# A change to a kernel

A Trainium2 kernel in raw Bass. Each change is traced through the code before it is run; then its result is given, and at the end why.

## The inputs

From the reference program:

~~~python
D_MODEL = 1024
BATCH = 1
SEQ = 512
DEPTH = 2
GRID_W = 64
CTX_LEN = 256
N_MIXERS = 2
HEAD_DIM = 64
N_Q_HEADS = D_MODEL // HEAD_DIM
N_KV_HEADS = N_Q_HEADS // 4
GQA_GROUP = N_Q_HEADS // N_KV_HEADS
Q_DIM = N_Q_HEADS * HEAD_DIM
KV_DIM = N_KV_HEADS * HEAD_DIM
WINDOW = 128
ATTN_BLOCK = 128
ROPE_THETA = 10000.0
ROPE_AXIS_DIM = HEAD_DIM // 2
CONV_WIDTH = 3
D_FF_DENSE = 2816
N_EXPERTS = 8
TOP_K = 2
D_FF_EXPERT = 3584
MOE_BLOCK = 128
LN_EPS = 1e-5
MASK_VALUE = -1e30
DEEPNORM_ALPHA = (2 * DEPTH) ** 0.25
DEEPNORM_BETA = (8 * DEPTH) ** -0.25
N_ATTN_LAYERS = (DEPTH + N_MIXERS - 1) // N_MIXERS
N_CONV_LAYERS = DEPTH // N_MIXERS
N_DENSE_LAYERS = (DEPTH + 1) // 2
N_MOE_LAYERS = DEPTH // 2
kernel_name = 'hybrid_window_gqa_shortconv_moe_dit'
_drawn_inputs = setup_inputs
def setup_inputs(seed: int = 0) -> dict:
    key = jax.random.key(seed)
    ks = jax.random.split(key, 22)
    D = D_MODEL
    def nrm(k, shape, scale):
        return jax.random.normal(k, shape, jnp.float32) * scale
    return {
        'x': nrm(ks[0], (BATCH, SEQ, D), 1.0),
        'c': nrm(ks[1], (BATCH, D), 1.0),
        'ctx': nrm(ks[2], (BATCH, CTX_LEN, D), 1.0),
        'c_ctx': nrm(ks[3], (D,), 1.0),
        'w_mod': nrm(ks[4], (DEPTH, D, 6 * D), 0.5 * D ** -0.5),
        'b_mod': nrm(ks[5], (DEPTH, 6 * D), 0.01),
        'ln_g': 1.0 + nrm(ks[6], (DEPTH, 2, D), 0.02),
        'ln_b': nrm(ks[7], (DEPTH, 2, D), 0.02),
        'attn_w_qkv': nrm(ks[8], (N_ATTN_LAYERS, D, Q_DIM + 2 * KV_DIM), D ** -0.5),
        'attn_w_o': nrm(ks[9], (N_ATTN_LAYERS, Q_DIM, D), Q_DIM ** -0.5 * DEEPNORM_BETA),
        'attn_sink': nrm(ks[10], (N_ATTN_LAYERS, N_Q_HEADS), 0.5),
        'conv_w_in': nrm(ks[11], (N_CONV_LAYERS, D, 3 * D), D ** -0.5),
        'conv_w': nrm(ks[12], (N_CONV_LAYERS, CONV_WIDTH, D), CONV_WIDTH ** -0.5),
        'conv_w_out': nrm(ks[13], (N_CONV_LAYERS, D, D), D ** -0.5 * DEEPNORM_BETA),
        'ffn_w1': nrm(ks[14], (N_DENSE_LAYERS, D, D_FF_DENSE), D ** -0.5),
        'ffn_w3': nrm(ks[15], (N_DENSE_LAYERS, D, D_FF_DENSE), D ** -0.5),
        'ffn_w2': nrm(ks[16], (N_DENSE_LAYERS, D_FF_DENSE, D), D_FF_DENSE ** -0.5 * DEEPNORM_BETA),
        'moe_router': nrm(ks[17], (N_MOE_LAYERS, D, N_EXPERTS), D ** -0.5),
        'moe_w1': nrm(ks[18], (N_MOE_LAYERS, N_EXPERTS, D, D_FF_EXPERT), D ** -0.5),
        'moe_w3': nrm(ks[19], (N_MOE_LAYERS, N_EXPERTS, D, D_FF_EXPERT), D ** -0.5),
        'moe_w2': nrm(ks[20], (N_MOE_LAYERS, N_EXPERTS, D_FF_EXPERT, D), D_FF_EXPERT ** -0.5 * DEEPNORM_BETA),
    }
def setup_inputs(seed=0):
    import zlib
    import numpy as np
    out = dict(_drawn_inputs(seed))
    spreads = {}
    factors = {'ctx': 6.689, 'c_ctx': 3.238, 'b_mod': 6.411, 'attn_sink': 64.0}
    for name, (base, spread) in spreads.items():
        noise = np.random.default_rng([zlib.crc32(name.encode()), seed]).standard_normal(out[name].shape)
        drawn = base * np.exp(spread * noise) if base else spread * noise
        out[name] = __import__('jax').numpy.asarray(drawn.astype(out[name].dtype))
    for name, factor in factors.items():
        out[name] = (out[name] * factor).astype(out[name].dtype)
    return out
~~~

## The kernel

This version passes the check below. Parts that the changes do not touch are left out, as marked.

~~~python
from contextlib import ExitStack, contextmanager
import concourse.bass as bass
from concourse import mybir
F32 = mybir.dt.float32
F32R = mybir.dt.float32r
I32 = mybir.dt.int32
U32 = mybir.dt.uint32
ALU = mybir.AluOpType
ACT = mybir.ActivationFunctionType
AX = mybir.AxisListType
P = 128
D = 1024
KD = D // P
T = 512
CTX = 256
HD = 64
NH = 16
NKV = 4
FF = 2816
NE = 8
FE = 3584
UNIT = 2048
BLK = 128
NBLK = T // BLK
WIN = 3 * BLK
NKEY = CTX + WIN
FF_PARTS = (8, 6, 8)
GROUPS = FE // 512
CAP = 256
MAX_OVER = 2 * T // (CAP + 1)
N_ROWS = (NE + MAX_OVER) * CAP
ALPHA = 4 ** 0.25
EPS = 1e-5
SCALE = HD ** -0.5
MASKED = -1e30
DOWN6 = ([0, 1], [2, 3, 4], [5, 6, 7])
ATT_STEPS = 3 * NH
SEGMENTS = [
# ... lines 39 to 41 left out
N_PRE = sum(n * b for _, n, b in SEGMENTS)
SLOT = {2: (0, 1), 3: (0, 1, 2), 4: (0, 1, 2, 1)}
MOD_A = 8
MOD_E = 12
MOD_B = 4
N_MODB = 7
MOD_AT = {"dn0": 0, "up1": 1, "dn1": 2, "up2": 3, "dn2": 4, "conv": 5, "co": 6}
SM = {}
# ... lines 50 to 54 left out
N_SM = _o
RC = {"ones": (0, 128), "upper": (128, 256), "iota": (256, 264), "base": (264, 272)}
N_RC = 272
class Turns:
    def __init__(self):
        self.at, self.levels = {}, []
    def n(self, key):
        v = self.at.get(key, 0) + 1
        self.at[key] = v
        for i, per in self.levels:
            if per.get(key):
                v = i * per[key] + v
        return v
    def skip(self, key, k):
        self.at[key] = self.at.get(key, 0) + k
    def last(self, key):
        self.skip(key, -1)
        return self.n(key)
    @contextmanager
    def loop(self, eng, count, per, start=0):
        before = dict(self.at)
        with eng.Fori(start, start + count) if isinstance(count, int) else eng.Fori(0, count) as i:
            self.levels.append((i - start if start else i, per))
            yield i
            self.levels.pop()
        for key in set(per) | set(self.at):
            did = self.at.get(key, 0) - before.get(key, 0)
            assert did == per.get(key, 0), (key, did, per.get(key, 0))
            if isinstance(count, int):
                self.at[key] = before.get(key, 0) + count * did
def program(nc, small, xT_in, ctxT_in, rope, maskin, rconst, lnrow, w_mod, w_pre, w_moe, out):
    with ExitStack() as ctx:
        def sem(name):
            return ctx.enter_context(nc.semaphore(name))
        base = 16512
        limit = 229344
        cur = [base]
        def put(name, shape, dt, at=None):
            size = 4
            for s in shape[1:]:
                size *= s
            off = cur[0] if at is None else at
            t = nc.alloc_sbuf_tensor_at(name, shape, dt, offset=off)
            if at is None:
                cur[0] += size
                assert cur[0] <= limit, (name, cur[0])
            else:
                assert at + size <= limit, (name, at + size)
            return t
        RAW = [put(f"raw{i}", [P, UNIT], F32) for i in range(4)]
        o_hi = cur[0]
        HI = [put(f"hi{i}", [P, UNIT], F32R) for i in range(3)]
        o_lo = cur[0]
        LO = [put(f"lo{i}", [P, UNIT], F32R) for i in range(3)]
        o_xz = cur[0]
        XZ = put("xz", [P, KD, T], F32)
        o_ah = cur[0]
        AH = put("ah", [P, KD, T], F32R)
        o_al = cur[0]
        AL = put("al", [P, KD, T], F32R)
        SMALL = put("small", [P, N_SM], F32)
        MOD = put("mod", [P, 2, 2 * 48], F32)
        COEF = put("coef", [P, 4, 4, KD], F32)
        CG = put("cg", [P, KD], F32)
        SILC = put("silc", [P, KD, 2], F32)
        IDR = put("idr", [P, P], F32R)
        NRM = put("nrm", [P, NH], F32)
        NM = put("nm", [P, NH], F32)
        LSUM = put("lsum", [P, NH], F32)
        ES = put("es", [P, NH], F32)
        RS = put("rs", [P, NH], F32)
        NSINK = put("nsink", [P, NH], F32)
        CWG = put("cwg", [P, 3, 2], F32)
        cur[0] = (cur[0] + 31) // 32 * 32
        r2 = cur[0]
        Q = put("q", [P, KD, T], F32, r2)
        CX = put("cx", [P, KD, CTX], F32, r2)
        K = put("k", [P, 2, T + 2 * BLK], F32, r2 + 16384)
        VH = put("vh", [P, NBLK + 2, 256], F32R, r2 + 22528)
        VL = put("vl", [P, NBLK + 2, 256], F32R, r2 + 28672)
        KCH = put("kch", [P, 2, CTX], F32R, r2 + 34816)
        KCL = put("kcl", [P, 2, CTX], F32R, r2 + 36864)
        VCH = put("vch", [P, 2, 256], F32R, r2 + 38912)
        VCL = put("vcl", [P, 2, 256], F32R, r2 + 40960)
        MASK = put("mask", [P, NBLK, 2 * BLK], F32R, r2 + 43008)
        o = r2 + 47104
        CXH = put("cxh", [P, KD, CTX], F32R, o)
        CXL = put("cxl", [P, KD, CTX], F32R, o + 8192)
        COS = put("cos", [P, T], F32, o + 16384)
        SIN = put("sin", [P, T], F32, o + 18432)
        ROT = put("rot", [P, T], F32, o + 20480)
        MASKF = put("maskf", [P, NBLK, 2 * BLK], F32, o)
        QSH = put("qsh", [P, KD, BLK], F32R, o)
        QSL = put("qsl", [P, KD, BLK], F32R, o + 4096)
        KSH = put("ksh", [P, 2, WIN], F32R, o + 8192)
        KSL = put("ksl", [P, 2, WIN], F32R, o + 11264)
        VSH = put("vsh", [P, 3, 256], F32R, o + 14336)
        VSL = put("vsl", [P, 3, 256], F32R, o + 17408)
        PR = [put(f"pr{i}", [P, NKEY], F32, o + 20480 + 2560 * i) for i in range(3)]
        PTH = [put(f"pth{i}", [P, 5, 2, BLK], F32R, o_hi + 8192 + 5120 * i) for i in range(2)]
        PTL = [put(f"ptl{i}", [P, 5, 2, BLK], F32R, at) for i, at in enumerate((o_hi + 8192 + 10240, o_lo + 8192))]
        FH = put("fh", [P, KD, T], F32R, r2)
        FL = put("fl", [P, KD, T], F32R, r2 + 16384)
        SG = [put(f"sg{i}", [P, T], F32, r2 + 32768 + 2048 * i) for i in range(2)]
        CS = put("cs", [P, 2, T], F32, r2 + 32768)
        UP = put("up", [P, 2, T + 2], F32, r2 + 36864)
        YC = put("yc", [P, 2, T], F32, r2 + 40992)
        o = limit // 32 * 32 - 18432
        ZS = put("zs", [P, T], F32, o)
        QS = put("qs", [P, T], F32, o + 2048)
        M2 = put("m2", [P, T], F32, o + 4096)
        VAR = put("var", [P, T], F32, o + 6144)
        RSTD = put("rstd", [P, T], F32, o + 8192)
        SQ = [put(f"sq{i}", [P, T], F32, o + 10240 + 2048 * i) for i in range(2)]
        TMP = [put(f"tmp{i}", [P, T], F32, o + 14336 + 2048 * i) for i in range(2)]
        TM2 = put("tm2", [P, 2, T], F32, o + 14336)
        assert r2 + 47104 + 28672 <= limit and r2 + 45152 <= o
        HF = put("hf", [P, KD, T], F32, o_ah)
        HT = put("ht", [P, 4, D], F32, o_al)
        XTH = put("xth", [P, KD, CAP], F32R, o_xz)
        XTL = put("xtl", [P, KD, CAP], F32R, o_xz + 8192)
        XR = put("xr", [P, 4, D], F32, r2)
        RAW += [put(f"raw{i}", [P, UNIT], F32, r2 + 16384 + 8192 * (i - 4)) for i in (4, 5)]
        XG = put("xg", [P, 2, D], F32, r2 + 32768)
        HH = put("hh", [P, 2, 2, CAP], F32R, r2 + 40960)
        HL = put("hl", [P, 2, 2, CAP], F32R, r2 + 45056)
        SE = put("se", [P, 2, 2 * CAP], F32, r2 + 49152)
        HE = put("he", [P, 2, 2 * CAP], F32, r2 + 53248)
        RT = put("rt", [P, N_RC], F32, r2 + 45088)
        ZT = put("zt", [P, D], F32, r2 + 46176)
        MP = [put(f"mp{i}", [P, 512], F32, o_lo + 16384 + 2048 * i) for i in range(4)]
        MP += [put(f"mp{i}", [P, 512], F32, o_hi + 18432 + 2048 * (i - 4)) for i in (4, 5)]
        SILP = put("silp", [P, KD, 32], F32, o_hi + 16384)
        SEL = put("sel", [P, 2], F32, o_hi + 17408)
        MT = put("mt", [P, 4, 256], F32, r2 + 46176)
        MSB = put("msb", [P, 2 * MOD_B, 256], F32, r2 + 50272)
        o = r2 + 65536
        LG = put("lg", [P, 4, NE], F32, o + 1088)
        MX = put("mx", [P, 4, 8], F32, o + 1216)
        IX = put("ix", [P, 4, 8], U32, o + 1344)
        IXF = put("ixf", [P, 4, 2], F32, o + 1472)
        OH = put("oh", [P, 2, 4, NE], F32, o + 1504)
        MM = put("mm", [P, 4, NE], F32, o + 1760)
        DD = put("dd", [P, 4, 4], F32, o + 1888)
        PB = put("pb", [P, 4, NE], F32, o + 1952)
        PT1 = put("pt1", [P, 4, NE], F32, o + 2080)
        DF = put("df", [P, 2, 4], F32, o + 2208)
        RF = put("rf", [P, 16], F32, o + 2240)
        OV = put("ov", [P, 3, NE], F32, o + 2304)
        ADJ = put("adj", [P, NE], F32, o + 2400)
        YS = put("ys", [P, 2, D], F32, o_al)
        o = r2 + 68000 // 32 * 32
        DI = put("di", [P, 2, 4], U32, o)
        GA = put("ga", [P, 2, 4], F32, o + 32)
        RI = put("ri", [P, 16], I32, o + 64)
        assert o + 128 <= limit
        LNR = put("lnr", [P, 2, D], F32, base)
        G2R = put("g2r", [P, D], F32, base + 8192)
        DG = put("dg", [P, KD, P], F32, base + 12288)
        YG = [[put(f"yg{i}{c}", [P, D], F32, base + 16384 + 8192 * i + 4096 * c) for c in range(2)] for i in range(2)]
        ZF = [put(f"zf{i}", [P, D], F32, base + 32768 + 4096 * i) for i in range(4)]
        BST = put("bst", [P, 2, 6], F32, base + 49152)
        BAG = put("bag", [P, 4], F32, base + 49280)
        PS = ctx.enter_context(nc.psum_tensor("ps", [P, 8, 512], F32))
        xg_d = nc.dram_tensor("dispatched_x", [N_ROWS, D], F32).ap()
        yg_d = nc.dram_tensor("expert_y", [N_ROWS, D], F32).ap()
        small_in, xin, cxin, rope_in, mask_in, rc_in, lnr_in = map(sem, (
            "small_in", "x_in", "ctx_in", "rope_in", "mask_in", "routing_const_in", "lnrow_in"))
# ... lines 223 to 227 left out
        modw_in, pool_step, mod_sums = sem("w_mod_in"), sem("pool_step"), sem("mod_sums")
        mod_full, mrow_ready = sem("mod_full"), sem("mrow_ready")
        mod_free = sem("mod_free")
        silp_zero, sel_ready, alpha_done = sem("silp_zero"), sem("sel_ready"), sem("alpha_done")
        dve_step = sem("dve_step")
        silc_ready, idr_ready, pads_ready = map(sem, ("silc_ready", "idr_ready", "pads_ready"))
        xz_ready, hf_ready = sem("xz_ready"), sem("hf_ready")
        tmp_ready, ah_ready, al_ready = map(sem, ("tmp_ready", "ah_ready", "al_ready"))
        ctx_tmp, cxh_ready, cxl_ready = map(sem, ("ctx_tmp", "cxh_ready", "cxl_ready"))
# ... lines 237 to 262 left out
        def sm(name):
            a, b = SM[name]
            return SMALL[:, a:b]
# ... lines 266 to 274 left out
        def scores_view(b):
            return PS[:, 2 * b:2 * b + 2, :].rearrange("p b n -> p (b n)")[:, 512 - CTX:512 + WIN]
        def raw8(s):
            return RAW[s][:].rearrange("p (k n) -> p k n", k=KD)
        def modcol(layer, chunk):
            a = layer * 48 + chunk * 8
            return MOD[:, 0, a:a + 8]
        def ring_per(units):
            per = {}
            for r in SLOT[units]:
                for key in ("raw", "hs", "ud"):
                    per[(key, r)] = per.get((key, r), 0) + 1
            return per
        MOE_BODY = [(p, p % 3) for p in range(6)]
        PER_EXP_RING = {}
# ... lines 290 to 293 left out
        def times(per, n):
            return {k: v * n for k, v in per.items()}
        def plus_ahead(per):
            per = dict(per)
            for r, h in MOE_BODY[:2]:
                for key in (("raw", r), ("hs", h), ("ud", h)):
                    if key in per:
                        per[key] += 1
            return per
        def pt_view():
            return PS[:, 4:6, :].rearrange("p b n -> p (b n)")[:, 0:NKEY].rearrange("p (c n) -> p c n", n=BLK)
        def out_view(g, f):
            return PS[HD * f:HD * f + HD, 6 + g % 2, :].rearrange("p (j f n) -> p j f n", j=2, f=2)[:, :, f, :]
# ... lines 307 to 346 left out
                def link(ins):
                    ins.then_inc(dve_step, 1)
                    dve.wait_ge(dve_step, t.n("step"))
# ... lines 350 to 377 left out
        def attention_pe(pe, three):
            pe.wait_ge(idr_ready, 2)
            with pe.Fori(0, NBLK) as b:
                pe.wait_ge(kvl_ready, b + 1)
                for h in range(NH + 4):
                    if h < NH:
# ... lines 384 to 392 left out
                        pe.matmul(edge, IDR[:], MASK[:, bass.ds(b, 1), :].rearrange("p o (c n) -> p (o c) n", c=2),
                                  start=False, stop=True, skip_group_check=True).then_inc(s_full[f], 1)
                    if 2 <= h < NH + 2:
                        o = h - 2
# ... lines 397 to 420 left out
        def _(sp):
            t = Turns()
            sp.dma_start(SMALL[:], small).then_inc(small_in, 16)
            def load(slot, src):
                sp.wait_ge(raw_used[slot], t.n(("raw", slot)))
                sp.dma_start(RAW[slot][:], src).then_inc(raw_loaded[slot], 16)
            for u in range(MOD_A):
                load(u % 4, w_mod[u])
            sp.dma_start(MASKF[:], maskin).then_inc(mask_in, 16)
            sp.dma_start(CX[:], ctxT_in).then_inc(cxin, 16)
            load(0, w_pre[0])
            sp.dma_start(XZ[:], xT_in).then_inc(xin, 16)
            load(1, w_pre[1])
            sp.dma_start(COS[:], rope[:, 0:T]).then_inc(rope_in, 16)
            sp.dma_start(SIN[:], rope[:, T:2 * T]).then_inc(rope_in, 16)
            for e in range(MOD_E // 2):
                load(2, w_mod[MOD_A + 2 * e])
# ... lines 438 to 453 left out
            def unit(i):
                return w_moe[bass.ds(i, 1), :, :].rearrange("o p n -> (o p) n") if not isinstance(i, int) else w_moe[i]
            def group(first):
                for j in range(2, 8):
                    load(j % 6, unit(first + j))
            for j in range(4):
                load(j, unit(j))
            sp.wait_ge(routed, 1)
            sp.wait_ge(scattered, 16 * 8)
            for j in range(4, 8):
                load(j % 6, unit(j))
# ... lines 465 to 470 left out
            with sp.If(n_over > 0):
# ... lines 472 to 474 left out
                with t.loop(sp, n_over, per_x) as x:
# ... lines 476 to 478 left out
                    with t.loop(sp, GROUPS, per_g) as g:
                        group(e * (6 * GROUPS) + g * 6)
            sp.wait_ge(y_done, 1)
            sp.dma_start(LNR[:], lnrow.rearrange("p (a n) -> p a n", a=2)).then_inc(lnr_in, 16)
            outv = out[0].rearrange("(t p) d -> t p d", p=P)
            for i in range(4):
                sp.wait_ge(out_ready, i + 1) if i < 3 else sp.wait_ge(out_last, 1)
                sp.dma_start(outv[i], ZF[i][:]).then_inc(out_done, 16)
            sp.wait_ge(out_done, 64)
        @block.gpsimd
        def _(pool):
            pool.wait_ge(ol_ready, 4 * NBLK)
            pool.dma_start(RT[:], rconst).then_inc(rc_in, 16)
            pool.wait_ge(zero_ready, 1)
# ... lines 493 to 500 left out
            def fetch(u):
                pool.dma_start(RAW[3][:], w_mod[MOD_A + MOD_E + u]).then_inc(modw_in, 16)
# ... lines 503 to 530 left out
            def rows(buf, i):
                at = slice(i * CAP, (i + 1) * CAP) if isinstance(i, int) else bass.ds(i * CAP, CAP)
                return buf[at, :].rearrange("(s p) n -> p s n", p=P)
            def store(i, n):
                pool.wait_ge(ys_a, n + 1)
                pool.wait_ge(ys_b, n + 1)
                pool.sem_inc(pool_turn, 1)
                pool.dma_start(rows(yg_d, i), YS[:]).then_inc(y_out, 16)
                pool.wait_ge(y_out, n * 16)
                pool.sem_inc(ys_free, 1)
# ... lines 541 to 568 left out
        def _(act):
            t = Turns()
            def full_split(r, h):
                act.wait_ge(raw_loaded[r], t.n(("raw", r)) * 16)
                act.wait_ge(unit_done[h], t.n(("hs", h)))
                act.activation(HI[h][:], RAW[r][:], ACT.Copy).then_inc(hi_ready[h], 1)
            def done(h):
                act.wait_ge(unit_done[h], t.n(("ud", h)) + 1)
# ... lines 577 to 586 left out
            act.activation(SILC[:].rearrange("p k v -> p (k v)"), sm("cc"), ACT.Silu)
            act.wait_ge(silp_zero, 1)
            act.activation(SILP[:, :, 0:2], sm("cc").rearrange("p (k v) -> p k v", v=2), ACT.Silu).then_inc(silc_ready, 1)
            act.activation(IDR[:], ident, ACT.Copy).then_inc(idr_ready, 1)
            for p in range(MOD_A // 2):
                act.wait_ge(raw_used[2 * (p % 2) + 1], 2 + p // 2)
                act.activation(MP[p][:], PS[:, p, :], ACT.Copy).then_inc(mrow_ready, 1)
            def mod_part(e):
                act.wait_ge(raw_used[3], 4 + e)
                act.wait_ge(mod_full, 1)
                act.activation(MP[e][:], PS[:, 6, :], ACT.Copy).then_inc(mrow_ready, 1)
            act.wait_ge(mask_in, 16)
            act.activation(MASK[:], MASKF[:], ACT.Copy).then_inc(idr_ready, 1)
            cnt = {"tmp": 0}
            def to_hi(k):
                cnt["tmp"] += 1
                act.wait_ge(tmp_ready, cnt["tmp"])
                act.activation(AH[:, k, :], TMP[k % 2][:], ACT.Copy).then_inc(ah_ready, 1)
            def scale_x(stage, k):
                act.activation(XZ[:, k, :], XZ[:, k, :], ACT.Identity, bias=COEF[:, stage, 3, k:k + 1],
                               scale=COEF[:, stage, 2, k:k + 1]).then_inc(xz_ready, 1)
            act.wait_ge(idr_ready, 2)
            for k in range(KD):
                act.wait_ge(ctx_tmp, k + 1)
                act.activation(CXH[:, k, :], TMP[k % 2][:, 0:CTX], ACT.Copy).then_inc(cxh_ready, 1)
            for r in range(4):
                t.skip(("raw", r), 2)
            full_split(0, 0)
            for k in range(KD):
                to_hi(k)
            for k in range(KD):
                act.activation(XZ[:, k, :], XZ[:, k, :], ACT.Copy, scale=ALPHA).then_inc(alpha_done, 1)
            for r in (2, 3):
                t.skip(("raw", r), MOD_E // 2)
            def layer_norm(stage):
                act.wait_ge(stats_full, stage)
                act.activation(M2[:], PS[:, 6, :], ACT.Square).then_inc(m2_ready, 1)
                act.wait_ge(var_ready, stage)
                act.activation(RSTD[:], VAR[:], ACT.Sqrt).then_inc(sd_ready, 1)
            zc = [0]
            def square(k):
                zc[0] += 1
                act.wait_ge(z_ready, zc[0])
                act.activation(SQ[k % 2][:], XZ[:, k, :], ACT.Square).then_inc(sq_ready, 1)
            fl = {"n": 0}
            for name, count, units in SEGMENTS:
                svs = SLOT[units]
                ns = units
                if name[:2] == "up":
                    f0 = fl["n"]
                    act.preload_act_table(ACT.Silu)
                    with t.loop(act, count, ring_per(units)) as i:
                        for j, h in enumerate(svs):
# ... lines 640 to 645 left out
                            act.activation(FH[:, bass.ds(i * ns + j, 1), :].rearrange("p o n -> p (o n)"),
                                           TMP[b][:], ACT.Copy).then_inc(fh_ready, 1)
                    fl["n"] += count * ns
                    continue
                if name == "conv":
                    with t.loop(act, count, ring_per(units)) as i:
                        for j, h in enumerate(svs):
# ... lines 653 to 655 left out
                            if j == 0:
                                act.activation(CS[:], PS[:, 0:2, :], ACT.Copy).then_inc(cs_ready, 1)
                            elif j == 2:
                                act.wait_ge(yc_ready, i + 1)
                                act.activation(FH[:, bass.ds(i * 2, 2), :], TM2[:], ACT.Copy).then_inc(fh_ready, 1)
                    continue
                if name == "q":
# ... lines 663 to 670 left out
                for j, h in enumerate(svs):
# ... lines 672 to 675 left out
                    if name == "kv" and j == 0:
                        act.activation(KCH[:].rearrange("p a n -> p (a n)"), PS[:, 2, :], ACT.Copy).then_inc(kvh_ready, 1)
                        mod_part(0)
                    if name == "kv" and j == 1:
# ... lines 680 to 714 left out
            def expert_round(r):
# ... lines 716 to 734 left out
                act.wait_ge(ys_free, r)
                act.activation(YS[:, 0, :].rearrange("p (b n) -> p b n", b=2), PS[:, 4:6, :], ACT.Copy).then_inc(ys_a, 1)
            def ahead():
                for r, h in MOE_BODY[:2]:
                    full_split(r, h)
            def unused():
                for _, h in MOE_BODY[:2]:
                    t.skip(("ud", h), 1)
# ... lines 743 to 753 left out
            act.wait_ge(g2_full, 1)
            act.activation(G2R[:].rearrange("p (b n) -> p b n", b=2), PS[:, 0:2, :], ACT.Copy).then_inc(g2_ready, 1)
            for i in range(4):
                act.wait_ge(yg_in[i % 2], 32 * (i // 2 + 1))
                act.activation(ZF[i][:], YG[i % 2][0][:], ACT.Copy, scale=GA[:, 0, i:i + 1]).then_inc(z_part, 1)
                act.wait_ge(v_ready, i + 1)
                act.activation(BAG[:, 3:4], BAG[:, 2:3], ACT.Sqrt).then_inc(sdf_ready, 1)
        @block.vector
        def _(dve):
            t = Turns()
            def step(ins):
                ins.then_inc(dve_step, 1)
                dve.wait_ge(dve_step, t.n("step"))
            def split(r, h):
                dve.wait_ge(hi_ready[h], t.n(("hs", h)))
                dve.tensor_tensor(LO[h][:], RAW[r][:], HI[h][:].bitcast(F32), ALU.subtract).then_inc(raw_used[r], 1)
            def done(h):
                dve.wait_ge(unit_done[h], t.n(("ud", h)) + 1)
            mf = [1]
            def mod_batch(n):
                first = MOD_A + MOD_E + n * MOD_B
                cols_ = slice(2 * first, 2 * (first + MOD_B))
                dve.wait_ge(mod_full, t.n("mod"))
                dve.scalar_tensor_tensor(out=MOD[:, 0, cols_], in0=PS[:, 7, 0:2 * MOD_B], scalar=float(D),
                                         in1=bmod[:, 0, cols_], op0=ALU.mult, op1=ALU.add).then_inc(mod_free, 1)
                mf[0] += 1
            dve.memset(SILP[:], 0.0).then_inc(silp_zero, 1)
            dve.memset(K[:, :, 0:BLK], 0.0)
            dve.memset(K[:, :, BLK + T:], 0.0)
# ... lines 783 to 789 left out
            step(dve.tensor_tensor(SEL[:], ident[:, 0:2], ident[:, 32:34], ALU.add))
            step(dve.tensor_tensor(SEL[:], SEL[:], ident[:, 64:66], ALU.add))
            dve.tensor_tensor(SEL[:], SEL[:], ident[:, 96:98], ALU.add).then_inc(sel_ready, 1)
            dve.wait_ge(mod_full, t.n("mod"))
            dve.tensor_tensor(MOD[:, :, 0:2 * MOD_A], PS[:, 7, 0:4 * MOD_A].rearrange("p (t v) -> p v t", v=2),
                              bmod[:, :, 0:2 * MOD_A], ALU.add).then_inc(mod_free, 1)
            mf[0] += 1
            dve.wait_ge(mod_free, mf[0])
            dve.tensor_scalar(COEF[:, 0, 0, :], modcol(0, 1), 1.0, None, ALU.add)
            step(dve.tensor_scalar(CG[:], MOD[:, 1, 8:16], 1.0, None, ALU.add))
            dve.wait_ge(cxin, 16)
            for k in range(KD):
                if k >= 2:
                    dve.wait_ge(cxl_ready, k - 1)
                dve.tensor_scalar(TMP[k % 2][:, 0:CTX], CX[:, k, :], CG[:, k:k + 1], MOD[:, 1, k:k + 1],
                                  ALU.mult, ALU.add).then_inc(ctx_tmp, 1)
                dve.wait_ge(ctx_tmp, k + 1)
                dve.wait_ge(cxh_ready, k + 1)
                dve.tensor_tensor(CXL[:, k, :], TMP[k % 2][:, 0:CTX], CXH[:, k, :].bitcast(F32),
                                  ALU.subtract).then_inc(cxl_ready, 1)
            nt = [0]
            def modulate(stage, shift, n_of):
                for k in range(KD):
                    n_of(k)
                    nt[0] += 1
                    if nl[0]:
                        dve.wait_ge(al_ready, nl[0])
                    dve.tensor_scalar(TMP[k % 2][:], XZ[:, k, :], COEF[:, stage, 0, k:k + 1], shift[:, k:k + 1],
                                      ALU.mult, ALU.add).then_inc(tmp_ready, 1)
                    if k >= 1:
                        low(k - 1)
                low(KD - 1)
            nl = [0]
            def low(k):
                nl[0] += 1
                dve.wait_ge(tmp_ready, nl[0])
                dve.wait_ge(ah_ready, nl[0])
                dve.tensor_tensor(AL[:, k, :], TMP[k % 2][:], AH[:, k, :].bitcast(F32),
                                  ALU.subtract).then_inc(al_ready, 1)
            split(0, 0)
            dve.wait_ge(xin, 16)
            dve.wait_ge(cxl_ready, KD)
            modulate(0, MOD[:, 0, 0:8], lambda k: None)
            dve.wait_ge(al_ready, KD)
            def coefs(stage, ln, layer, ch_shift, ch_scale):
                c = COEF[:, stage]
                dve.wait_ge(mod_free, mf[0])
                g, b = lng[:, ln, :], lnb[:, ln, :]
                step(dve.tensor_scalar(c[:, 2, :], modcol(layer, ch_scale), 1.0, None, ALU.add))
                dve.tensor_tensor(c[:, 0, :], c[:, 2, :], g, ALU.mult)
                step(dve.tensor_tensor(c[:, 3, :], c[:, 2, :], b, ALU.mult))
                step(dve.tensor_tensor(c[:, 1, :], c[:, 3, :], modcol(layer, ch_shift), ALU.add))
                dve.tensor_scalar(c[:, 2, :], g, ALPHA, None, ALU.mult)
                step(dve.tensor_scalar(c[:, 3, :], b, ALPHA, None, ALU.mult))
            def norm_start(stage):
                dve.wait_ge(m2_ready, stage)
                dve.scalar_tensor_tensor(out=VAR[:], in0=PS[:, 7, :], scalar=EPS, in1=M2[:], op0=ALU.add,
                                         op1=ALU.subtract).then_inc(var_ready, 1)
                for k in range(4):
                    dve.tensor_tensor(XZ[:, k, :], XZ[:, k, :], PS[:, 6, :], ALU.subtract)
                dve.wait_ge(sd_ready, stage)
                step(dve.reciprocal(RSTD[:], RSTD[:]))
                for k in range(4, KD):
                    ins = dve.tensor_tensor(XZ[:, k, :], XZ[:, k, :], PS[:, 6, :], ALU.subtract)
                step(ins)
            def norm_k(k):
                step(dve.tensor_tensor(XZ[:, k, :], XZ[:, k, :], RSTD[:], ALU.mult))
            nz = [0]
            ns_ = [0]
            def residual(k, src, gate):
                return dve.scalar_tensor_tensor(out=XZ[:, k, :], in0=src, scalar=gate[:, k:k + 1], in1=XZ[:, k, :],
                                                op0=ALU.mult, op1=ALU.add)
# ... lines 862 to 1112 left out
            def unused():
                for _, h in MOE_BODY[:2]:
                    t.skip(("ud", h), 1)
# ... lines 1116 to 1135 left out
            def fstep(ins):
                fn[0] += 1
                ins.then_inc(fs, 1)
                dve.wait_ge(fs, fn[0])
            for i in range(4):
# ... lines 1141 to 1156 left out
                fstep(dve.reciprocal(BAG[:, 3:4], BAG[:, 3:4]))
                dve.tensor_scalar(z[:], z[:], BAG[:, 0:1], BAG[:, 3:4], ALU.subtract, ALU.mult).then_inc(n_ready, 1)
                if i == 3:
                    dve.wait_ge(n_ready, 4)
# ... lines 1161 to 1165 left out
        def _(pe):
            t = Turns()
            def three(outp, wh, wl, ah, al, first, last):
                pe.matmul(outp, wh, ah, start=first, stop=False, skip_group_check=True)
                pe.matmul(outp, wh, al, start=False, stop=False, skip_group_check=True)
                return pe.matmul(outp, wl, ah, start=False, stop=last, skip_group_check=True)
            def ready(r, h):
                pe.wait_ge(hi_ready[h], t.n(("hs", h)))
                pe.wait_ge(raw_used[r], t.n(("raw", r)) + 1)
            def pair(p):
                pe.wait_ge(pair_free[p], t.n(("pair", p)))
            def unit_k(h, outs, ah=AH, al=AL, arrived=None):
                hi = HI[h][:].rearrange("p (k n) -> p k n", k=KD)
                lo = LO[h][:].rearrange("p (k n) -> p k n", k=KD)
                for c, k in walk(arrived):
                    if c == 0:
                        here(arrived, k)
                    ins = three(outs[c], hi[:, k, c * P:(c + 1) * P], lo[:, k, c * P:(c + 1) * P],
                                ah[:, k, :], al[:, k, :], k == 0, k == KD - 1)
                ins.then_inc(unit_done[h], 1)
            def walk(arrived):
                if arrived is None:
                    return [(c, k) for c in range(2) for k in range(KD)]
                return [(c, k) for k in range(KD) for c in range(2)]
            def here(arrived, k):
                if arrived is not None:
                    pe.wait_ge(al_ready, arrived + k + 1)
            pe.wait_ge(silc_ready, 1)
            def mod_unit(r, outs):
                pe.wait_ge(raw_loaded[r], t.n(("raw", r)) * 16)
                for k in range(KD):
                    j = 32 * (k % 4)
                    ins = pe.matmul(outs[j:j + 32, :], SILP[:, k, :], raw8(r)[:, k, :], start=(k < 4), stop=(k >= 4),
                                    skip_group_check=True, tile_position=(0, j))
                ins.then_inc(raw_used[r], 1)
            for u in range(MOD_A):
                mod_unit(u % 4, PS[:, u // 2, (u % 2) * 256:(u % 2 + 1) * 256])
            pe.wait_ge(sel_ready, 1)
            pe.wait_ge(mod_free, t.n("mod"))
            for p in range(MOD_A // 2):
                pe.wait_ge(mrow_ready, p + 1)
                for c in range(4):
                    at = 2 * (4 * p + c)
                    ins = pe.matmul(PS[:, 7, at:at + 2], MP[p][:, c * P:(c + 1) * P], SEL[:], start=True, stop=True,
                                    skip_group_check=True)
            ins.then_inc(mod_full, 1)
            def mod_pair(e):
                if e:
                    pe.wait_ge(mrow_ready, MOD_A // 2 + e)
                for j in range(2):
                    mod_unit(2 + j, PS[:, 6, j * 256:(j + 1) * 256])
            def mod_cols(e):
                if e == 0:
                    pe.wait_ge(mod_free, t.n("mod"))
                pe.wait_ge(mrow_ready, MOD_A // 2 + e + 1)
                for c in range(4):
                    at = 4 * e + c
                    ins = pe.matmul(PS[:, 7, at:at + 1], MP[e][:, c * P:(c + 1) * P], SEL[:, 0:1], start=True, stop=True,
                                    skip_group_check=True)
                if e == MOD_E // 2 - 1:
                    ins.then_inc(mod_full, 1)
            pe.wait_ge(cxl_ready, KD)
            def stats(stage):
                pe.wait_ge(stats_in, stage)
                pe.wait_ge(mod_free, t.n("mod"))
                pe.matmul(PS[:, 6, :], mean_w, ZS[:], start=True, stop=True)
                pe.matmul(PS[:, 7, :], mean_w, QS[:], start=True, stop=True).then_inc(stats_full, 1)
            fl_n = 0
            def mod_batch(n):
                pe.wait_ge(mod_sums, (n + 1) * MOD_B)
                pe.wait_ge(mod_free, t.n("mod"))
                for c in range(2 * MOD_B):
                    at = (n % 2) * MOD_B + c // 2
                    ins = pe.matmul(PS[:, 7, c:c + 1], MSB[:, at, (c % 2) * P:(c % 2 + 1) * P], mean_w[:, 0:1],
                                    start=True, stop=True, skip_group_check=True)
                ins.then_inc(mod_full, 1)
            for name, count, units in SEGMENTS:
# ... lines 1243 to 1247 left out
                if name == "kv":
                    for r, h, j in pos:
# ... lines 1250 to 1252 left out
                        if j == 0:
                            pair(0)
                            pair(1)
                            for c in range(2):
                                for k in range(KD):
                                    three(PS[:, 2, c * CTX:(c + 1) * CTX], hi[:, k, c * P:(c + 1) * P],
                                          lo[:, k, c * P:(c + 1) * P], CXH[:, k, :], CXL[:, k, :], k == 0, k == KD - 1)
                            unit_k(h, [PS[:, 0, :], PS[:, 1, :]], arrived=0)
                            mod_pair(0)
                        else:
# ... lines 1263 to 1341 left out
            def rows(i):
                if i >= 2:
                    pe.wait_ge(tr_free, i - 1)
                else:
                    pair(1 + i)
                src = HF if i < 4 else XZ
                for k in range(KD):
                    ins = pe.transpose(PS[:, 2 + 2 * (i % 2) + k // 4, (k % 4) * P:(k % 4 + 1) * P],
                                       src[:, k, (i % 4) * P:(i % 4 + 1) * P], ident)
                ins.then_inc(tr_full, 1)
# ... lines 1352 to 1370 left out
            def turn_hidden(q, tiles):
                pe.wait_ge(he_ready, t.n("he"))
                for k in range(2):
                    for s in range(tiles):
                        ins = pe.transpose(PS[:, 2 * q, k * CAP + s * P:k * CAP + (s + 1) * P],
                                           HE[:, q, s * 256 + k * P:s * 256 + (k + 1) * P], ident)
                ins.then_inc(ht_full, 1)
# ... lines 1378 to 1427 left out
            def unused():
                for r, h in MOE_BODY[:2]:
                    ready(r, h)
                    pe.sem_inc(unit_done[h], 1)
# ... lines 1432 to 1446 left out
def kernel(**inputs):
# ... lines 1448 to 1452 left out
    def cols(w):
        return w.reshape(KD, P, -1, 256).transpose(2, 1, 0, 3).reshape(-1, P, UNIT)
# ... lines 1455 to 1458 left out
    split = {
        "kv": cols(wqkv[:, D:]), "q": cols(wqkv[:, :D][:, feat]), "o": cols(a["attn_w_o"][0][feat]),
        "co": cols(a["conv_w_out"][0]),
        "conv": cols(a["conv_w_in"][0]).reshape(3, 4, P, UNIT)[[1, 2, 0]].transpose(1, 0, 2, 3).reshape(12, P, UNIT),
    }
# ... lines 1464 to 1490 left out
    def put(name, v):
        lo, hi = SM[name]
        small[:, lo:hi] = v.reshape(P, hi - lo)
# ... lines 1494 to 1508 left out
    rope = np.concatenate([np.tile(np.cos(ang), (2, 1)), np.tile(np.sin(ang) * sign, (2, 1))], axis=1).astype(f)
# ... lines 1510 to 1528 left out
    args = [nc.dram_tensor(k, v.shape, F32, kind="ExternalInput").ap() for k, v in arrays.items()]
    args.append(nc.dram_tensor("out", (1, T, D), F32, kind="ExternalOutput").ap())
# ... lines 1531 to 1534 left out
~~~

## The check

Each version is built for the chip and then run in the instruction-level simulator with its race detector on. The run must end, and the outputs must be finite and agree with the reference within bounds. A version can fail by a data race, a semaphore race, a deadlock, NaN or inf, wrong values, a read of memory that it has not written, or a refusal by the build. The simulator fills memory that was never written with NaN and refuses most reads of bytes that still belong to an earlier tile. The race detector takes semaphore waits and drains, with what follows from them, as order. Queue order serves between TensorE's matmuls and transposes, except in the row-tile case below; on another engine it does not order a compute instruction's write after an earlier compute instruction's read, whatever the distance. It also counts as data races, when nothing orders them, two engines on one PSUM bank and 32-partition quadrant, reads included; two matmuls from different row tiles of one tiling mode into one bank and quadrant; and two Pool instructions in which different Q7 cores both read or both write the same 16 partitions, the cores being counted from each operand's start partition. A wait on an engine's compute instruction covers its earlier compute instructions. Most reads of SBUF or PSUM bytes last written under another tensor's name are refused, padding included.

## Change 1, to the kernel above

~~~diff
--- before.py
+++ after.py
@@ -228,7 +228,7 @@
         modw_in, pool_step, mod_sums = sem("w_mod_in"), sem("pool_step"), sem("mod_sums")
         mod_full, mrow_ready = sem("mod_full"), sem("mrow_ready")
         mod_free = sem("mod_free")
-        silp_zero, sel_ready, alpha_done = sem("silp_zero"), sem("sel_ready"), sem("alpha_done")
+        silp_zero, sel_ready, alpha_done, cg_ready = map(sem, ("silp_zero", "sel_ready", "alpha_done", "cg_ready"))
         dve_step = sem("dve_step")
         silc_ready, idr_ready, pads_ready = map(sem, ("silc_ready", "idr_ready", "pads_ready"))
         xz_ready, hf_ready = sem("xz_ready"), sem("hf_ready")
@@ -424,12 +424,14 @@
             def load(slot, src):
                 sp.wait_ge(raw_used[slot], t.n(("raw", slot)))
                 sp.dma_start(RAW[slot][:], src).then_inc(raw_loaded[slot], 16)
-            for u in range(MOD_A):
+            for u in range(6):
                 load(u % 4, w_mod[u])
-            sp.dma_start(MASKF[:], maskin).then_inc(mask_in, 16)
             sp.dma_start(CX[:], ctxT_in).then_inc(cxin, 16)
             load(0, w_pre[0])
+            for u in (6, 7):
+                load(u % 4, w_mod[u])
             sp.dma_start(XZ[:], xT_in).then_inc(xin, 16)
+            sp.dma_start(MASKF[:], maskin).then_inc(mask_in, 16)
             load(1, w_pre[1])
             sp.dma_start(COS[:], rope[:, 0:T]).then_inc(rope_in, 16)
             sp.dma_start(SIN[:], rope[:, T:2 * T]).then_inc(rope_in, 16)
@@ -588,15 +590,19 @@
             act.wait_ge(silp_zero, 1)
             act.activation(SILP[:, :, 0:2], sm("cc").rearrange("p (k v) -> p k v", v=2), ACT.Silu).then_inc(silc_ready, 1)
             act.activation(IDR[:], ident, ACT.Copy).then_inc(idr_ready, 1)
-            for p in range(MOD_A // 2):
+            def mod_row(p):
                 act.wait_ge(raw_used[2 * (p % 2) + 1], 2 + p // 2)
                 act.activation(MP[p][:], PS[:, p, :], ACT.Copy).then_inc(mrow_ready, 1)
+            for p in range(3):
+                mod_row(p)
+            for r in range(4):
+                t.skip(("raw", r), 2)
+            full_split(0, 0)
+            mod_row(3)
             def mod_part(e):
                 act.wait_ge(raw_used[3], 4 + e)
                 act.wait_ge(mod_full, 1)
                 act.activation(MP[e][:], PS[:, 6, :], ACT.Copy).then_inc(mrow_ready, 1)
-            act.wait_ge(mask_in, 16)
-            act.activation(MASK[:], MASKF[:], ACT.Copy).then_inc(idr_ready, 1)
             cnt = {"tmp": 0}
             def to_hi(k):
                 cnt["tmp"] += 1
@@ -605,19 +611,23 @@
             def scale_x(stage, k):
                 act.activation(XZ[:, k, :], XZ[:, k, :], ACT.Identity, bias=COEF[:, stage, 3, k:k + 1],
                                scale=COEF[:, stage, 2, k:k + 1]).then_inc(xz_ready, 1)
-            act.wait_ge(idr_ready, 2)
+            act.wait_ge(cxin, 16)
+            act.wait_ge(cg_ready, 1)
             for k in range(KD):
-                act.wait_ge(ctx_tmp, k + 1)
-                act.activation(CXH[:, k, :], TMP[k % 2][:, 0:CTX], ACT.Copy).then_inc(cxh_ready, 1)
-            for r in range(4):
-                t.skip(("raw", r), 2)
-            full_split(0, 0)
+                act.activation(CXH[:, k, :], CX[:, k, :], ACT.Identity, bias=MOD[:, 1, k:k + 1],
+                               scale=CG[:, k:k + 1]).then_inc(cxh_ready, 1)
+            act.wait_ge(xin, 16)
             for k in range(KD):
-                to_hi(k)
+                act.activation(AH[:, k, :], XZ[:, k, :], ACT.Identity, bias=MOD[:, 0, k:k + 1],
+                               scale=COEF[:, 0, 0, k:k + 1]).then_inc(ah_ready, 1)
+            cnt["tmp"] += KD
+            act.wait_ge(tmp_ready, KD)
             for k in range(KD):
                 act.activation(XZ[:, k, :], XZ[:, k, :], ACT.Copy, scale=ALPHA).then_inc(alpha_done, 1)
             for r in (2, 3):
                 t.skip(("raw", r), MOD_E // 2)
+            act.wait_ge(mask_in, 16)
+            act.activation(MASK[:], MASKF[:], ACT.Copy).then_inc(idr_ready, 1)
             def layer_norm(stage):
                 act.wait_ge(stats_full, stage)
                 act.activation(M2[:], PS[:, 6, :], ACT.Square).then_inc(m2_ready, 1)
@@ -790,23 +800,27 @@
             step(dve.tensor_tensor(SEL[:], ident[:, 0:2], ident[:, 32:34], ALU.add))
             step(dve.tensor_tensor(SEL[:], SEL[:], ident[:, 64:66], ALU.add))
             dve.tensor_tensor(SEL[:], SEL[:], ident[:, 96:98], ALU.add).then_inc(sel_ready, 1)
+            split(0, 0)
             dve.wait_ge(mod_full, t.n("mod"))
             dve.tensor_tensor(MOD[:, :, 0:2 * MOD_A], PS[:, 7, 0:4 * MOD_A].rearrange("p (t v) -> p v t", v=2),
                               bmod[:, :, 0:2 * MOD_A], ALU.add).then_inc(mod_free, 1)
             mf[0] += 1
             dve.wait_ge(mod_free, mf[0])
             dve.tensor_scalar(COEF[:, 0, 0, :], modcol(0, 1), 1.0, None, ALU.add)
-            step(dve.tensor_scalar(CG[:], MOD[:, 1, 8:16], 1.0, None, ALU.add))
+            dve.tensor_scalar(CG[:], MOD[:, 1, 8:16], 1.0, None, ALU.add).then_inc(cg_ready, 1)
+            dve.wait_ge(cg_ready, 1)
             dve.wait_ge(cxin, 16)
-            for k in range(KD):
-                if k >= 2:
-                    dve.wait_ge(cxl_ready, k - 1)
-                dve.tensor_scalar(TMP[k % 2][:, 0:CTX], CX[:, k, :], CG[:, k:k + 1], MOD[:, 1, k:k + 1],
-                                  ALU.mult, ALU.add).then_inc(ctx_tmp, 1)
-                dve.wait_ge(ctx_tmp, k + 1)
-                dve.wait_ge(cxh_ready, k + 1)
-                dve.tensor_tensor(CXL[:, k, :], TMP[k % 2][:, 0:CTX], CXH[:, k, :].bitcast(F32),
-                                  ALU.subtract).then_inc(cxl_ready, 1)
+            for k in range(KD + 1):
+                if k < KD:
+                    if k >= 2:
+                        dve.wait_ge(cxl_ready, k - 1)
+                    dve.tensor_scalar(TMP[k % 2][:, 0:CTX], CX[:, k, :], CG[:, k:k + 1], MOD[:, 1, k:k + 1],
+                                      ALU.mult, ALU.add).then_inc(ctx_tmp, 1)
+                if k >= 1:
+                    dve.wait_ge(ctx_tmp, k)
+                    dve.wait_ge(cxh_ready, k)
+                    dve.tensor_tensor(CXL[:, k - 1, :], TMP[(k - 1) % 2][:, 0:CTX], CXH[:, k - 1, :].bitcast(F32),
+                                      ALU.subtract).then_inc(cxl_ready, 1)
             nt = [0]
             def modulate(stage, shift, n_of):
                 for k in range(KD):
@@ -826,7 +840,6 @@
                 dve.wait_ge(ah_ready, nl[0])
                 dve.tensor_tensor(AL[:, k, :], TMP[k % 2][:], AH[:, k, :].bitcast(F32),
                                   ALU.subtract).then_inc(al_ready, 1)
-            split(0, 0)
             dve.wait_ge(xin, 16)
             dve.wait_ge(cxl_ready, KD)
             modulate(0, MOD[:, 0, 0:8], lambda k: None)
@@ -1198,17 +1211,22 @@
                     ins = pe.matmul(outs[j:j + 32, :], SILP[:, k, :], raw8(r)[:, k, :], start=(k < 4), stop=(k >= 4),
                                     skip_group_check=True, tile_position=(0, j))
                 ins.then_inc(raw_used[r], 1)
-            for u in range(MOD_A):
-                mod_unit(u % 4, PS[:, u // 2, (u % 2) * 256:(u % 2 + 1) * 256])
             pe.wait_ge(sel_ready, 1)
             pe.wait_ge(mod_free, t.n("mod"))
-            for p in range(MOD_A // 2):
-                pe.wait_ge(mrow_ready, p + 1)
-                for c in range(4):
-                    at = 2 * (4 * p + c)
-                    ins = pe.matmul(PS[:, 7, at:at + 2], MP[p][:, c * P:(c + 1) * P], SEL[:], start=True, stop=True,
-                                    skip_group_check=True)
+            for p in range(MOD_A // 2 + 1):
+                if p < MOD_A // 2:
+                    if p == MOD_A // 2 - 1:
+                        t.skip(("raw", 0), 1)
+                    for j in range(2):
+                        mod_unit((2 * p + j) % 4, PS[:, p, j * 256:(j + 1) * 256])
+                if p >= 1:
+                    pe.wait_ge(mrow_ready, p)
+                    for c in range(4):
+                        at = 2 * (4 * (p - 1) + c)
+                        ins = pe.matmul(PS[:, 7, at:at + 2], MP[p - 1][:, c * P:(c + 1) * P], SEL[:], start=True,
+                                        stop=True, skip_group_check=True)
             ins.then_inc(mod_full, 1)
+            t.skip(("raw", 0), -1)
             def mod_pair(e):
                 if e:
                     pe.wait_ge(mrow_ready, MOD_A // 2 + e)
@@ -1224,7 +1242,6 @@
                                     skip_group_check=True)
                 if e == MOD_E // 2 - 1:
                     ins.then_inc(mod_full, 1)
-            pe.wait_ge(cxl_ready, KD)
             def stats(stage):
                 pe.wait_ge(stats_in, stage)
                 pe.wait_ge(mod_free, t.n("mod"))
@@ -1253,10 +1270,12 @@
                         if j == 0:
                             pair(0)
                             pair(1)
-                            for c in range(2):
-                                for k in range(KD):
+                            for k in range(KD):
+                                pe.wait_ge(cxl_ready, k + 1)
+                                for c in range(2):
                                     three(PS[:, 2, c * CTX:(c + 1) * CTX], hi[:, k, c * P:(c + 1) * P],
-                                          lo[:, k, c * P:(c + 1) * P], CXH[:, k, :], CXL[:, k, :], k == 0, k == KD - 1)
+                                          lo[:, k, c * P:(c + 1) * P], CXH[:, k, :], CXL[:, k, :],
+                                          (c, k) == (0, 0), k == KD - 1)
                             unit_k(h, [PS[:, 0, :], PS[:, 1, :]], arrived=0)
                             mod_pair(0)
                         else:
~~~

### Trace

1. The hunks in order.
   - Semaphores: `cg_ready` is new.
   - SP queue: w_mod units 0 to 5, CX, `w_pre[0]`, w_mod units 6 and 7, XZ, then MASKF, which used to precede CX. It touches `raw_used`, `raw_loaded`, `cxin`, `xin` and `mask_in`.
   - ACT, first part: `mod_row(0..2)`, `full_split(0, 0)`, `mod_row(3)`. The MASKF to MASK copy is removed from here.
   - ACT, second part: CXH comes from CX, and AH from XZ, by Identity with scale and bias. The MASK copy now comes after the ALPHA scaling.
   - DVE, first part: `split(0, 0)` moves before the `mod_full` wait. CG signals `cg_ready`, and the CXL loop is skewed by one.
   - DVE, second part: the old `split(0, 0)` is gone.
   - PE, first part: mod units and column matmuls are interleaved over banks 0 to 3 and 7.
   - PE, second part: the global `cxl_ready` wait is removed.
   - PE kv: the loop is k-outer, with a wait per k and one start flag on bank 2.

2. Semaphore declaration: `map` gives four semaphores for four names. This is legal, and `cg_ready` has one incrementer, the CG instruction.

3. SP loads. Is any slot count out of step? Slot 0 takes units 0 and 4, then `w_pre[0]`, waiting for `raw_used[0]` at 1, 2 and 3. Slot 2 takes units 2 and 6, waiting for 1 and 2; slot 3 is the same with 3 and 7. `mod_row` waits for `raw_used[1] >= 2` after one use, which agrees with an initial 1. The per-slot sequences equal the old ones. `w_pre[0]` needs PE to finish unit 4 only, and units 6 and 7 need units 2 and 3, so this queue holds no cycle.

4. PE mod loop by hand. At p=0 units 0 and 1 go to bank 0. At p=1 units 2 and 3 go to bank 1, then `mrow_ready >= 1` and columns 0 to 7 of bank 7. At p=3 units 6 and 7 use slots 2 and 3, then `mrow_ready >= 3`. At p=4 only the columns for MP[3] remain. The skip of `("raw", 0)` by +1 and later -1 surrounds calls on slots 2 and 3 only, so it changes no wait. ACT reads bank p-1 after the `raw_used` increment on that pair's last matmul, while PE writes bank p or 7. No bank is shared at that time.

5. Can ACT's early `full_split(0, 0)` block? It waits for `raw_loaded[0] >= 48`, which needs unit 4 used. PE reaches unit 4 at p=2, before its `mrow_ready >= 2` wait, and before that needs `mrow_ready >= 1`, which ACT gave in `mod_row(0)`. `split(0, 0)` on DVE follows `sel_ready`, so PE has what it needs. HI[0] spans `o_hi` to `o_hi + 8192`. SILP and SEL start at `o_hi + 16384` and MP[4] at `o_hi + 18432`. LO[0] ends 8192 bytes before MP[0]. The bytes are disjoint and no cycle forms.

6. ACT's new CXH instructions read CX, MOD and CG. `cxin >= 16` covers CX. DVE writes MOD, waits on `mod_free`, writes COEF, then CG with `.then_inc(cg_ready, 1)`. The wait on CG's instruction covers the earlier COEF too. ScalarE computes `func(scale * in + bias)` with per-partition [P, 1] operands, as the Trainium skill's "ScalarE: Activation LUTs" states, so the operands are legal.

7. Where do the CXH writes land? The layout sets `o = r2 + 47104`. `CXH = put("cxh", [P, KD, CTX], F32R, o)` takes 8*256*4 = 8192 bytes from o. `MASKF = put("maskf", [P, NBLK, 2 * BLK], F32, o)` takes 4*256*4 = 4096 bytes from the same o. So MASKF lies on CXH[:, 0:4, :].
   In the old code ACT waited for `mask_in`, copied MASKF to MASK, and only then wrote CXH. The old order of ACT's instructions, with `idr_ready >= 2`, kept the two apart.

8. What keeps them apart now? ACT waits for `cxin >= 16` and `cg_ready >= 1`, then writes CXH for k=0 to 7. `mask_in` is waited for only after the XZ scaling. On the other side, SP issues `sp.dma_start(MASKF[:], maskin)` after loading units 6 and 7 and XZ; its last waits are `raw_used[2] >= 2` and `raw_used[3] >= 2`. Those say nothing about CXH.
   `cg_ready` follows `mod_full`, so units 6 and 7 have landed. MASKF is issued after those loads, but their completion does not imply its completion. Even `xin` would not cover it: "DMA: Bandwidth & Descriptors" in the Trainium skill says DMAs through the same engine are not ordered. The MASKF write and the CXH writes for k=0 to 3 are therefore unordered in either direction.

9. The consequence for values. If MASKF lands first, ACT overwrites it with CXH for k=0 to 3, and the later `act.activation(MASK[:], MASKF[:], ACT.Copy)` reads bytes last written as CXH. If it lands last, DVE and PE read mask data as context. The first conflicting access is a CXH write or the DMA write itself, earlier than the MASK read. The stale-name read would be a second fault behind it.

10. DVE's CXL loop. At k=0 and 1, TMP[0] and TMP[1] are written; CXL[0] waits for `ctx_tmp >= 1` and `cxh_ready >= 1`. At k=2 `cxl_ready >= 1` frees TMP[0]. At k=8 only CXL[7] is made. The TMP reuse is sound.

11. AH and XZ. ACT writes AH after `xin`, with MOD and COEF covered by step 6. DVE's `modulate` reads XZ and signals `tmp_ready`; ACT waits for KD = 8 before scaling XZ in place. `low(k)` waits for `ah_ready`, already on its way without `tmp_ready`. Neither side waits on the other in a ring.

12. kv on PE. Bank 2 was read by `mod_row(2)`, and PE waited for `mrow_ready >= 3`. With start only at (c,k)=(0,0), the bank's bits are cleared once. The first c=1 matmul finds its columns clear and overwrites, as "PSUM — Partial Sum Buffer" in the Trainium skill describes. The per-k waits for `cxl_ready >= k + 1` cover CXH too, since CXL[k] was made after CXH[k].

13. Weighing. Counts, bank use, operands and the kv flags hold. The MASKF load has lost the order that protected the bytes shared with CXH, and no printed wait restores it. The overlap is by explicit offset and holds on every schedule. The forecast is an SBUF data race between the mask DMA and ACT's CXH writes, with a refused read of MASKF as the next fault in line.

Verdict before the run: it fails with a data race (chance of passing: 3 in 100).

### Result

The version failed with a data race.

~~~text
RaceCondition: Single-core race (core 0)
WRITE(cxh_85) without proper synchronization with prior op WRITE(maskf_90) that updates mask_in to 16, but this WRITE only waited on mask_in >= 0. The prior op is SDMA packets on HWDGE queue of SP (qSPDynamicHW) engines 0,1,2,3,4,5,6,7,8,9,10,11,12,13,14,15 (#12 on engine 0).
Prior Instruction I-199 :  SP DMACopy out=[dt.float32@maskf_90_set:[[1024, 128], [1, 1024]]] in=[dt.float32@mask_set:[[1024, 128], [1, 1024]]] queue=qSPDynamicHW mode=Copy oob_is_err=True cce_op=AluOpType.bypass single_packet=False ant_dge_precooked=True  update:S[mask_in]+=16
Current Instruction I-1266 : ACT Activation wait:S[cg_ready]>=1 out=[dt.float32r@cxh_85_set:[[2048, 128], [1, 256]]] in=[dt.float32@cx_76_set:[[2048, 128], [1, 256]], dt.float32@mod_63_set+96:[[192, 128], [1, 1]], dt.float32@cg_65_set:[[8, 128], [1, 1]], 0] func=ActivationFunctionType.Identity  update:S[cxh_ready]++1
~~~

## Trying a fix

Steps 7 and 8 found it: I-199's MASKF write, counted by `mask_in`, races I-1266's CXH write, whose mask wait is 0. MASKF needs bytes apart from CXH; Q's upper half keeps the new order. Step 11 missed ACT's own XZ reads before scaling; they need `ah_ready`.

~~~diff
--- before.py
+++ after.py
@@ -144,5 +144,5 @@
         SIN = put("sin", [P, T], F32, o + 18432)
         ROT = put("rot", [P, T], F32, o + 20480)
-        MASKF = put("maskf", [P, NBLK, 2 * BLK], F32, o)
+        MASKF = put("maskf", [P, NBLK, 2 * BLK], F32, r2 + 8192)
         QSH = put("qsh", [P, KD, BLK], F32R, o)
         QSL = put("qsl", [P, KD, BLK], F32R, o + 4096)
@@ -623,4 +623,5 @@
             cnt["tmp"] += KD
             act.wait_ge(tmp_ready, KD)
+            act.wait_ge(ah_ready, KD)
             for k in range(KD):
                 act.activation(XZ[:, k, :], XZ[:, k, :], ACT.Copy, scale=ALPHA).then_inc(alpha_done, 1)
~~~

CX ends at r2 + 8192 and MASKF at r2 + 12288, below K at r2 + 16384. Q's writes likely follow later `hi_ready` waits, which cover ACT's mask copy. `tmp_ready >= 8` covers only six AH instructions through `al_ready`; the new wait covers all eight and their increments come earlier on ACT, so it cannot block. The left-out Q writes and another hidden fault remain the risks, both fairly small. Chance of passing: 84 in 100.

The patched version passed the check.

The run confirms that giving MASKF bytes apart from CXH cures the reported race; it was not run on a chip. The added wait plays no part in that cure. It orders the scaling of `XZ[:, 6, :]` and `XZ[:, 7, :]` after ACT's own AH reads of them, which `tmp_ready >= 8` does not cover and which queue order on ACT does not order by the check's rule. That need is read from the code: no run reported a fault there or tested the wait alone. Where Q is written was a guess at left-out lines. All of change 1's reordering stays.

## Why change 1 failed

A DMA's landing is shown by its own completion semaphore, not by its place on the queue, as the Trainium skill's page on DMA says. Before the change, ACT's wait on `mask_in`, its mask copy and `idr_ready` at 2 all preceded the CXH writes, and so protected the shared bytes.

A chip would be exposed too: CXH can overwrite a mask that landed first, or a mask that lands later can replace context slices (not run).

The trace in hindsight. The forecast of the trace was right, and steps 7 and 8 decided it. One detail of step 5 is off: SILP starts at `o_hi + 16384`, but SEL starts at `o_hi + 17408`; both still lie above HI[0], so its conclusion stands. Step 11 examines waits between ACT and DVE, but does not ask what orders ACT's scaling after ACT's own AH reads. The patched version keeps the early split, the interleaved mod units, the skewed CXL loop, the direct AH writes and the single start flag, and the check reports nothing against them together; no run tested one of them alone. The refused read of MASKF in step 9 never showed, and separate bytes remove its cause.

To carry over. When a change moves a DMA load or its consuming copy past other writes, look up the buffer's explicit offset and check every tensor sharing those bytes, since the old instruction order and its wait may have been what kept them apart.
